# Tile-by-tile pipelining of the output projection, residual add, FFN norm, transpose and router logits

A Trainium2 kernel in raw Bass, reviewed for correctness before it was run.

## The reference

~~~python
import math
import jax
import jax.numpy as jnp
from jax import lax
import numpy as np
D_MODEL = 1024
BATCH = 1
SEQ = 256
DEPTH = 1
DEC_BATCH = 1
DEC_SEQ = 64
PAST_LEN = 512
CHUNK = 64
Q_BLOCK = 128
FOX_HD = 64
FOX_HEADS = (D_MODEL // 2) // FOX_HD
FOX_W = FOX_HEADS * FOX_HD
DIFF_HD = 64
DIFF_HEADS = (D_MODEL // 2) // (2 * DIFF_HD)
DIFF_W = DIFF_HEADS * 2 * DIFF_HD
MIX_WIDTH = FOX_W + DIFF_W
OFF_FQ = 0
OFF_FK = OFF_FQ + FOX_W
OFF_FV = OFF_FK + FOX_W
OFF_FF = OFF_FV + FOX_W
OFF_DQ = OFF_FF + FOX_HEADS
OFF_DK = OFF_DQ + DIFF_W
OFF_DV = OFF_DK + DIFF_W
IN_COLS = OFF_DV + DIFF_W
NUM_BUCKETS = 32
MAX_DISTANCE = 128
N_EXPERTS = 32
TOP_K = 4
D_FF = D_MODEL
SWIGLU_LIMIT = 7.0
SWIGLU_ALPHA = 1.702
PLE_DIM = 256
NORM_EPS = 1e-6
SUBLN_EPS = 1e-5
NEG_INF = -1e30
FORGET_BIAS_INIT = 2.0
kernel_name = "fox_diff_hybrid_moe_stream_step"
def _rmsnorm(x, g, eps=NORM_EPS):
    xf = x.astype(jnp.float32)
    y = xf * lax.rsqrt(jnp.mean(xf * xf, axis=-1, keepdims=True) + eps)
    return (y * g.astype(jnp.float32)).astype(x.dtype)
def _t5_bucket(rel):
    nb = NUM_BUCKETS // 2
    max_exact = nb // 2
    ret = jnp.where(rel > 0, nb, 0)
    n = jnp.abs(rel)
    nf = jnp.maximum(n, max_exact).astype(jnp.float32)
    large = max_exact + (jnp.log(nf / max_exact) / math.log(MAX_DISTANCE / max_exact)
                         * (nb - max_exact)).astype(jnp.int32)
    large = jnp.minimum(large, nb - 1)
    return ret + jnp.where(n < max_exact, n, large)
def _sweep_queries(block_fn, tq):
    qb = min(Q_BLOCK, tq)
    starts = jnp.arange(tq // qb, dtype=jnp.int32) * qb
    out = lax.map(lambda s: block_fn(s, qb), starts)
    out = jnp.moveaxis(out, 0, 1)
    b, nb = out.shape[0], out.shape[1]
    return out.reshape((b, nb * qb) + out.shape[3:])
def _fox_attention(q, k, v, c_q, c_k, q_pos, k_pos):
    scale = 1.0 / math.sqrt(FOX_HD)
    c_k_t = jnp.transpose(c_k, (0, 2, 1))[:, :, None, :]
    def block(start, qb):
        qblk = lax.dynamic_slice_in_dim(q, start, qb, axis=1)
        cq = lax.dynamic_slice_in_dim(c_q, start, qb, axis=1)
        qp = lax.dynamic_slice_in_dim(q_pos, start, qb)
        s = (jnp.einsum('bqhd,bkhd->bhqk', qblk, k).astype(jnp.float32) * scale
             + jnp.transpose(cq, (0, 2, 1))[..., None] - c_k_t)
        s = jnp.where(k_pos[None, :] <= qp[:, None], s, NEG_INF)
        p = jax.nn.softmax(s, axis=-1)
        return jnp.einsum('bhqk,bkhd->bqhd', p.astype(v.dtype), v)
    return _sweep_queries(block, q.shape[1])
def _diff_attention(q, k, v, q_pos, k_pos, rel_table, lam):
    scale = 1.0 / math.sqrt(DIFF_HD)
    def block(start, qb):
        qblk = lax.dynamic_slice_in_dim(q, start, qb, axis=1)
        qp = lax.dynamic_slice_in_dim(q_pos, start, qb)
        s = jnp.einsum('bqhmd,bkhmd->bhmqk', qblk, k).astype(jnp.float32) * scale
        bias = rel_table[_t5_bucket(k_pos[None, :] - qp[:, None])]
        s = s + jnp.transpose(bias, (2, 0, 1))[None, :, None].astype(jnp.float32)
        visible = (k_pos[None, :] // CHUNK) <= (qp[:, None] // CHUNK)
        s = jnp.where(visible, s, NEG_INF)
        a = jax.nn.softmax(s, axis=-1)
        w = a[:, :, 0] - lam * a[:, :, 1]
        return jnp.einsum('bhqk,bkhe->bqhe', w.astype(v.dtype), v)
    return _sweep_queries(block, q.shape[1])
def _moe(h, w_r, b_r, w_gate, b_gate, w_up, b_up, w_down, b_down):
    b, t, d = h.shape
    hf = h.reshape(b * t, d)
    logits = (hf @ w_r + b_r).astype(jnp.float32)
    top_v, top_i = lax.top_k(logits, TOP_K)
    top_w = jax.nn.softmax(top_v, axis=-1)
    combine = jnp.sum(jax.nn.one_hot(top_i, N_EXPERTS, dtype=jnp.float32) * top_w[..., None], axis=1)
    def expert(acc, xs):
        wg, bg, wu, bu, wd, bd, c = xs
        g = jnp.minimum(hf @ wg + bg, SWIGLU_LIMIT)
        u = jnp.clip(hf @ wu + bu, -SWIGLU_LIMIT, SWIGLU_LIMIT)
        y = ((u + 1.0) * (g * jax.nn.sigmoid(SWIGLU_ALPHA * g))) @ wd + bd
        return acc + c[:, None].astype(y.dtype) * y, None
    y, _ = lax.scan(expert, jnp.zeros_like(hf),
                    (w_gate, b_gate, w_up, b_up, w_down, b_down, combine.T))
    return y.reshape(b, t, d)
def _layer(x, p_i, past, lw, lambda_init):
    (g_mix, w_in, b_forget, diff_lambda, diff_subln_g, rel_table, w_o, g_ffn,
     w_r, b_r, w_gate, b_gate, w_up, b_up, w_down, b_down, g_ple, w_ple_gate, w_ple_proj) = lw
    pk_f, pv_f, plogf, pk_d, pv_d = past
    b, t, _ = x.shape
    past_len = pk_f.shape[1]
    h = _rmsnorm(x, g_mix)
    u = h @ w_in
    fq = u[..., OFF_FQ:OFF_FK].reshape(b, t, FOX_HEADS, FOX_HD)
    fk = u[..., OFF_FK:OFF_FV].reshape(b, t, FOX_HEADS, FOX_HD)
    fv = u[..., OFF_FV:OFF_FF].reshape(b, t, FOX_HEADS, FOX_HD)
    logf = jax.nn.log_sigmoid((u[..., OFF_FF:OFF_DQ] + b_forget).astype(jnp.float32))
    dq = u[..., OFF_DQ:OFF_DK].reshape(b, t, DIFF_HEADS, 2, DIFF_HD)
    dk = u[..., OFF_DK:OFF_DV].reshape(b, t, DIFF_HEADS, 2, DIFF_HD)
    dv = u[..., OFF_DV:IN_COLS].reshape(b, t, DIFF_HEADS, 2 * DIFF_HD)
    k_pos = jnp.arange(past_len + t, dtype=jnp.int32)
    q_pos = past_len + jnp.arange(t, dtype=jnp.int32)
    kf_all = jnp.concatenate([pk_f, fk], axis=1)
    vf_all = jnp.concatenate([pv_f, fv], axis=1)
    c_all = jnp.cumsum(jnp.concatenate([plogf.astype(jnp.float32), logf], axis=1), axis=1)
    o_f = _fox_attention(fq, kf_all, vf_all, c_all[:, past_len:], c_all, q_pos, k_pos)
    dl = diff_lambda.astype(jnp.float32)
    lam = jnp.exp(jnp.sum(dl[0] * dl[1])) - jnp.exp(jnp.sum(dl[2] * dl[3])) + lambda_init
    kd_all = jnp.concatenate([pk_d, dk], axis=1)
    vd_all = jnp.concatenate([pv_d, dv], axis=1)
    o_d = _diff_attention(dq, kd_all, vd_all, q_pos, k_pos, rel_table, lam)
    o_d = _rmsnorm(o_d, diff_subln_g, SUBLN_EPS) * (1.0 - lambda_init)
    mixed = jnp.concatenate([o_f.reshape(b, t, FOX_W), o_d.reshape(b, t, DIFF_W)], axis=-1)
    x = x + mixed @ w_o
    x = x + _moe(_rmsnorm(x, g_ffn), w_r, b_r, w_gate, b_gate, w_up, b_up, w_down, b_down)
    x = x + (p_i @ w_ple_proj) * jax.nn.sigmoid(_rmsnorm(x, g_ple) @ w_ple_gate)
    return x, (fk, fv, logf.astype(x.dtype), dk, dv)
def setup_inputs(seed: int = 0) -> dict:
    key = jax.random.key(seed)
    ks = iter(jax.random.split(key, 40))
    f32 = jnp.float32
    def nrm(shape, scale=1.0):
        return jax.random.normal(next(ks), shape, f32) * scale
    inp = {}
    inp["x_prompt"] = nrm((BATCH, SEQ, D_MODEL))
    inp["x_sample"] = nrm((DEC_BATCH, DEC_SEQ, D_MODEL))
    inp["p_prompt"] = nrm((DEPTH, BATCH, SEQ, PLE_DIM))
    inp["p_sample"] = nrm((DEPTH, DEC_BATCH, DEC_SEQ, PLE_DIM))
    inp["cache_fox_k"] = nrm((DEPTH, DEC_BATCH, PAST_LEN, FOX_HEADS, FOX_HD))
    inp["cache_fox_v"] = nrm((DEPTH, DEC_BATCH, PAST_LEN, FOX_HEADS, FOX_HD))
    inp["cache_fox_logf"] = jax.nn.log_sigmoid(FORGET_BIAS_INIT + nrm((DEPTH, DEC_BATCH, PAST_LEN, FOX_HEADS)))
    inp["cache_diff_k"] = nrm((DEPTH, DEC_BATCH, PAST_LEN, DIFF_HEADS, 2, DIFF_HD))
    inp["cache_diff_v"] = nrm((DEPTH, DEC_BATCH, PAST_LEN, DIFF_HEADS, 2 * DIFF_HD))
    inp["g_mix"] = 1.0 + nrm((DEPTH, D_MODEL), 0.02)
    inp["w_in"] = nrm((DEPTH, D_MODEL, IN_COLS), D_MODEL ** -0.5)
    inp["b_forget"] = FORGET_BIAS_INIT + nrm((DEPTH, FOX_HEADS), 0.1)
    inp["diff_lambda"] = nrm((DEPTH, 4, DIFF_HD), 0.1)
    inp["diff_subln_g"] = 1.0 + nrm((DEPTH, 2 * DIFF_HD), 0.02)
    inp["rel_bias_table"] = nrm((NUM_BUCKETS, DIFF_HEADS), 0.1)
    inp["w_o"] = nrm((DEPTH, MIX_WIDTH, D_MODEL), MIX_WIDTH ** -0.5)
    inp["g_ffn"] = 1.0 + nrm((DEPTH, D_MODEL), 0.02)
    inp["w_router"] = nrm((DEPTH, D_MODEL, N_EXPERTS), D_MODEL ** -0.5)
    inp["b_router"] = nrm((DEPTH, N_EXPERTS), 0.01)
    inp["w_gate"] = nrm((DEPTH, N_EXPERTS, D_MODEL, D_FF), D_MODEL ** -0.5)
    inp["b_gate"] = nrm((DEPTH, N_EXPERTS, D_FF), 0.01)
    inp["w_up"] = nrm((DEPTH, N_EXPERTS, D_MODEL, D_FF), D_MODEL ** -0.5)
    inp["b_up"] = nrm((DEPTH, N_EXPERTS, D_FF), 0.01)
    inp["w_down"] = nrm((DEPTH, N_EXPERTS, D_FF, D_MODEL), D_FF ** -0.5)
    inp["b_down"] = nrm((DEPTH, N_EXPERTS, D_MODEL), 0.01)
    inp["g_ple"] = 1.0 + nrm((DEPTH, D_MODEL), 0.02)
    inp["w_ple_gate"] = nrm((DEPTH, D_MODEL, D_MODEL), D_MODEL ** -0.5)
    inp["w_ple_proj"] = nrm((DEPTH, PLE_DIM, D_MODEL), PLE_DIM ** -0.5)
    inp["g_final"] = 1.0 + nrm((D_MODEL,), 0.02)
    return inp
def reference(x_prompt, x_sample, p_prompt, p_sample,
              cache_fox_k, cache_fox_v, cache_fox_logf, cache_diff_k, cache_diff_v,
              g_mix, w_in, b_forget, diff_lambda, diff_subln_g, rel_bias_table, w_o,
              g_ffn, w_router, b_router, w_gate, b_gate, w_up, b_up, w_down, b_down,
              g_ple, w_ple_gate, w_ple_proj, g_final):
    bp = x_prompt.shape[0]
    dt = x_prompt.dtype
    empty_past = (jnp.zeros((bp, 0, FOX_HEADS, FOX_HD), dt),
                  jnp.zeros((bp, 0, FOX_HEADS, FOX_HD), dt),
                  jnp.zeros((bp, 0, FOX_HEADS), dt),
                  jnp.zeros((bp, 0, DIFF_HEADS, 2, DIFF_HD), dt),
                  jnp.zeros((bp, 0, DIFF_HEADS, 2 * DIFF_HD), dt))
    xp, xs = x_prompt, x_sample
    rows_p = [[] for _ in range(5)]
    rows_s = [[] for _ in range(5)]
    for i in range(DEPTH):
        lambda_init = 0.8 - 0.6 * math.exp(-0.3 * i)
        lw = (g_mix[i], w_in[i], b_forget[i], diff_lambda[i], diff_subln_g[i], rel_bias_table,
              w_o[i], g_ffn[i], w_router[i], b_router[i], w_gate[i], b_gate[i], w_up[i], b_up[i],
              w_down[i], b_down[i], g_ple[i], w_ple_gate[i], w_ple_proj[i])
        xp, new_p = _layer(xp, p_prompt[i], empty_past, lw, lambda_init)
        past_s = (cache_fox_k[i], cache_fox_v[i], cache_fox_logf[i], cache_diff_k[i], cache_diff_v[i])
        xs, new_s = _layer(xs, p_sample[i], past_s, lw, lambda_init)
        for j in range(5):
            rows_p[j].append(new_p[j])
            rows_s[j].append(new_s[j])
    y_prompt = _rmsnorm(xp, g_final)
    y_sample = _rmsnorm(xs, g_final)
    return (y_prompt, y_sample,
            jnp.stack(rows_p[0]), jnp.stack(rows_p[1]), jnp.stack(rows_p[2]),
            jnp.stack(rows_p[3]), jnp.stack(rows_p[4]),
            jnp.stack(rows_s[0]), jnp.stack(rows_s[1]), jnp.stack(rows_s[2]),
            jnp.stack(rows_s[3]), jnp.stack(rows_s[4]))
_drawn_inputs = setup_inputs
def setup_inputs(seed=0):
    import zlib
    import numpy as np
    out = dict(_drawn_inputs(seed))
    spreads = {}
    factors = {'b_gate': 8.0, 'b_up': 8.0, 'b_down': 8.0, 'g_ple': 44.966, 'g_final': 7.454}
    for name, (base, spread) in spreads.items():
        noise = np.random.default_rng([zlib.crc32(name.encode()), seed]).standard_normal(out[name].shape)
        drawn = base * np.exp(spread * noise) if base else spread * noise
        out[name] = jnp.asarray(drawn.astype(out[name].dtype))
    for name, factor in factors.items():
        out[name] = (out[name] * factor).astype(out[name].dtype)
    return out
~~~

## The kernel before

This version passed the check below.

Parts that the change does not touch are left out, as marked.

~~~python
from contextlib import ExitStack
import math
import numpy as np
import concourse.bass as bass
from concourse import mybir
F32 = mybir.dt.float32
F32R = mybir.dt.float32r
I32 = mybir.dt.int32
U32 = mybir.dt.uint32
ALU = mybir.AluOpType
ACT = mybir.ActivationFunctionType
AXX = mybir.AxisListType.X
P = 128
D = 1024
DC = D // P
SEQ, DEC, PAST = 256, 64, 512
NTOK = SEQ + DEC
ROWS = [128, 128, 64]
COL = [64, 192, 0]
NT = 3
FH, HD = 8, 64
DH = 4
GW = 512
CHUNK = 64
OFF_FF = 3 * GW
IN_COLS = 6 * GW + FH
NEG = -1e30
SCALE = 1.0 / math.sqrt(HD)
LAMBDA_INIT = 0.8 - 0.6 * math.exp(-0.3 * 0)
EPS, SUB_EPS = 1e-6, 1e-5
NE, TOPK = 32, 4
LIMIT, ALPHA = 7.0, 1.702
PLE = 256
NB, MAXD = 32, 128
KEYS = PAST + NTOK
SLOTS = 64
RUNS = NTOK // SLOTS
EXTRA = NTOK * TOPK // (SLOTS + 1) + 1
ITEMS = NE + EXTRA
COLS = ITEMS + 2
FAR = 4096
RING = 6
PPI = 6
HALF = 4
WB = 4
HP = HALF * 512
SC = [(0, 128), (128, 384), (384, 960)]
SW = 960
BC = [(512, 640), (384, 640), (0, 576)]
BW = 640
# ... lines 51 to 64 left out
def build(nc, A, O):
    ctx = ExitStack()
    with ctx:
        def sb(name, shape, dt=F32):
            return ctx.enter_context(nc.sbuf_tensor(name, shape, dt))
        def sem(name):
            return ctx.enter_context(nc.semaphore(name))
        ps = ctx.enter_context(nc.psum_tensor("ps", [P, 8, 512], F32))
        psf = ps[:, :, :].rearrange("p b n -> p (b n)")
        with nc.sbuf_tensor("ring", [P, RING, DC * 512], F32) as ring:
            pass
        wl = [sb(f"wl{slot}", [P, DC * 512], F32R) for slot in range(RING)]
        with nc.sbuf_tensor("early", [P, 2, DC * 512], F32) as early:
            pass
        wh = sb("wh", [P, WB, HP], F32R)
        X = sb("X", [P, NT, D])
        H = sb("H", [P, NT, D])
        with nc.sbuf_tensor("hT", [P, DC, NTOK], F32) as hT:
# ... lines 83 to 86 left out
        area = sb("area", [P, 9216])
        def piece(slot):
            return ring[:, slot, :].rearrange("p (c n) -> p c n", c=DC)
        qT = [area[:, x * 1280:(x + 1) * 1280].rearrange("p (m n) -> p m n", m=4) for x in range(2)]
# ... lines 91 to 101 left out
        S = ring[:, 1, 0:4 * SW].rearrange("p (b n) -> p b n", b=4)
# ... lines 103 to 106 left out
        CT = ring[0:FH, 5, 3072:3072 + KEYS]
# ... lines 108 to 126 left out
        L = cut(NT * NE).rearrange("p (t n) -> p t n", t=NT)
# ... lines 128 to 141 left out
        II = cut(SLOTS)
# ... lines 143 to 154 left out
        LF = sb("LF", [P, NT, FH])
        LC = sb("LC", [P, 4, FH])
# ... lines 157 to 190 left out
        yscr = nc.dram_tensor("expert_rows", [NTOK * TOPK, D], F32, kind="Internal").ap()
        rscr = nc.dram_tensor("rel_by_distance", [DH, P, 769], F32, kind="Internal").ap()
        x_in, g_in, small_in, kc_in, vc_in, ff_in, tab_in = [sem(n) for n in ("x_in", "g_in", "small_in", "kc_in", "vc_in", "ff_in", "tab_in")]
        bias_in, rel_out, rel_in, out_dma = [sem(n) for n in ("bias_in", "rel_out", "rel_in", "out_dma")]
        wpre = [sem(f"wpre{i}") for i in range(8)]
        consts = sem("consts")
        relvec = sem("relvec")
        negsel_ok = sem("negsel_ok")
        dve_seq, act_seq, pool_seq = sem("dve_seq"), sem("act_seq"), sem("pool_seq")
        sumsq, rstd_ok, rows_ok = sem("sumsq"), sem("rstd_ok"), sem("rows_ok")
        gT_ps, gT_sb = sem("gT_ps"), sem("gT_sb")
        hT_ps, hT_sb = sem("hT_ps"), sem("hT_sb")
        kc_ps, kc_sb = sem("kc_ps"), sem("kc_sb")
        ff_ps, zabs, lse, lf_ok = sem("ff_ps"), sem("zabs"), sem("lse"), sem("lf_ok")
        ct_ps, ct_sb = sem("ct_ps"), sem("ct_sb")
        u_ps, u_sb = sem("u_ps"), sem("u_sb")
        kr_ps, kr_sb = sem("kr_ps"), sem("kr_sb")
        s_ps, s_sb, exp_ok, prob_ok = sem("s_ps"), sem("s_sb"), sem("exp_ok"), sem("prob_ok")
        pt_ps, pt_sb, o_ps, o_sb = sem("pt_ps"), sem("pt_sb"), sem("o_ps"), sem("o_sb")
        sub_ss, sub_rstd, mixed_ok = sem("sub_ss"), sem("sub_rstd"), sem("mixed_ok")
        b_ps, b_sb = sem("b_ps"), sem("b_sb")
        wo_ps, x1_ok = sem("wo_ps"), sem("x1_ok")
        lg_ps, mask_ok, pos_ps, top_ok, w_exp = sem("lg_ps"), sem("mask_ok"), sem("pos_ps"), sem("top_ok"), sem("w_exp")
        y_out = sem("y_out")
        items_ok, scatter_turn = sem("items_ok"), sem("scatter_turn")
        wst = [sem(f"wst{i}") for i in range(RING)]
        wh_ok, wl_ok = sem("wh_ok"), sem("wl_ok")
        half_done = sem("half_done")
        rows_sb, sum_ps = sem("rows_sb"), sem("sum_ps")
        pick_ok, hg_ps, hg_sb = sem("pick_ok"), sem("hg_ps"), sem("hg_sb")
        tok_h, tok_ok, act_h, act_lo = sem("tok_h"), sem("tok_ok"), sem("act_h"), sem("act_lo")
        g_sb, sig_ok, up_sb, act_ok = sem("g_sb"), sem("sig_ok"), sem("up_sb"), sem("act_ok")
        y_half, y_sb, rowi_ok, y_dma, yrow_free = sem("y_half"), sem("y_sb"), sem("rowi_ok"), sem("y_dma"), sem("yrow_free")
        pair_ok, need_ok, rank_ps, table_ps = sem("pair_ok"), sem("need_ok"), sem("rank_ps"), sem("table_ps")
        bd_in, comb_ok, comb_ps, comb_sb, bd_ps = [sem(n) for n in ("bd_in", "comb_ok", "comb_ps", "comb_sb", "bd_ps")]
        tail_in = [sem(f"tail_in{i}") for i in range(4)]
        yg = [sem(f"yg{i}") for i in range(NT)]
        x2_ok, pT_ps, pT_sb, pj_ps, gt_ps, tg_ok, x3_ok = [sem(n) for n in ("x2_ok", "pT_ps", "pT_sb", "pj_ps", "gt_ps", "tg_ok", "x3_ok")]
        block = ctx.enter_context(nc.Block())
        PRE_SLOT = [0, 1, 2, 3, 4, 0, 3, 4]
        OFF_D = OFF_FF + FH
        PRE_COL = [OFF_D, OFF_D + GW, OFF_D + 2 * GW, 0, GW, 2 * GW]
        GROUPS = [4, 8, 11, 15, 19, 22]
        PRODUCTS = [(pc, m) for pc, kind in enumerate("qkvqkv") for m in range(3 if kind == "v" else 4)]
        FILL = [1, 1, 2, 1, 2, 1, 2, 1]
        FILLED = [GROUPS[2] + sum(FILL[:u]) for u in range(len(FILL) + 1)]
# ... lines 237 to 241 left out
        OUT_PRE = 10 * 16
# ... lines 243 to 245 left out
        UNITS = [(1, u // 2, u % 2) for u in range(8)] + [(0, h // 2, h % 2) for h in range(8)]
        OUTS = [(2 * i, 2 * i + 1) for i in range(DH)] + [(8 + h,) for h in range(FH)]
        OUT_OF = {u: i for i, us in enumerate(OUTS) for u in us}
        NU, NO = len(UNITS), len(OUTS)
# ... lines 250 to 271 left out
        FIRST, SECOND = (None, 0), (None, 1)
        @block.sync
        def _(sp):
# ... lines 275 to 280 left out
            def load_pre(i):
                src = w_in[:, :, PRE_COL[i]:PRE_COL[i] + GW] if i < 6 else w_o[:, :, (i - 6) * GW:(i - 5) * GW]
                sp.dma_start(piece(PRE_SLOT[i]), src).then_inc(wpre[i], 16)
            for i in range(5):
                load_pre(i)
            for x, n in enumerate(("cache_fox_v", "cache_diff_v")):
                sp.dma_start(vcache[x], A[n].rearrange(RE[n], p=P)).then_inc(vc_in, 16)
            sp.wait_ge(relvec, 1)
            sp.dma_start(rscr[:, :, 0:768], bvec.unsqueeze(1).to_broadcast([DH, P, 768])).then_inc(rel_out, 16)
            sp.wait_ge(rel_out, 16)
            skew = bass.AP(rscr.tensor, P - 1, [[768, P], [769 * P, DH], [1, BW]])
# ... lines 292 to 295 left out
            def load(e, r, slot):
                src = wexp[r // 2][bass.ds(e, 1), :, :, (r % 2) * GW:(r % 2 + 1) * GW].rearrange("a p c n -> (a p) c n") \
                    if not isinstance(e, int) else wexp[r // 2][e, :, :, (r % 2) * GW:(r % 2 + 1) * GW]
                sp.dma_start(piece(slot), src).then_inc(wst[slot], 16)
            def wait_used(i, s):
                sp.wait_ge(half_done, lin(i, 2 * PPI, 2 * s - 14))
# ... lines 302 to 306 left out
            for s in (1, 2, 5):
                load(0, s, s)
            sp.wait_ge(wo_ps, 2 * NT)
            for s in (3, 4):
                load(0, s, s)
# ... lines 312 to 333 left out
            wait_used(end, 0)
            sp.dma_start(wple[0], A["w_ple_gate"][0].rearrange("(c p) n -> p c n", p=P)[:, :, 0:GW]).then_inc(tail_in[0], 16)
            wait_used(end, 2)
            sp.dma_start(bdown, A["b_down"][0]).then_inc(bd_in, 16)
            for s in range(4, PPI):
                wait_used(end, s)
                load(e, s, s)
            sp.dma_start(wple[1], A["w_ple_gate"][0].rearrange("(c p) n -> p c n", p=P)[:, :, GW:D]).then_inc(tail_in[1], 16)
            sp.dma_start(wproj, A["w_ple_proj"][0].rearrange("(c p) n -> p c n", p=P)).then_inc(tail_in[2], 16)
            sp.dma_start(prow[:, 0:2, :], A["p_prompt"][0, 0].rearrange("(t p) n -> p t n", p=P)).then_inc(tail_in[3], 16)
            sp.dma_start(prow[0:DEC, 2, :], A["p_sample"][0, 0]).then_inc(tail_in[3], 16)
            sp.dma_start(gfin, A["g_final"].rearrange("(a n) -> a n", a=1).to_broadcast([P, D])).then_inc(tail_in[3], 16)
            sp.wait_ge(rows_ok, 4 * NT)
            sp.dma_start(O["y_prompt"][0].rearrange("(t p) n -> p t n", p=P), H[:, 0:2, :]).then_inc(y_out, 16)
            sp.dma_start(O["y_sample"][0], H[0:DEC, 2, :]).then_inc(y_out, 16)
            sp.wait_ge(y_out, 32)
        @block.gpsimd
        def _(pool):
# ... lines 352 to 361 left out
            link(g.memset(ident[:, :], 1.0))
            tri(ident[:, :], 0, P, ALU.is_equal, 0.0, 1.0).then_inc(consts, 1)
            g.memset(half[:, :], -0.5)
            link(g.memset(upto, 1.0))
# ... lines 366 to 369 left out
            g.affine_select(out=causal, in_=causal, compare_op=ALU.is_ge, fill=NEG, base=PAST,
                            pattern=[[-1, BW]], channel_multiplier=1)
            g.memset(ones[:, :], 1.0).then_inc(consts, 1)
            def power(tile, width, scale, eps, src_sem, src_n, dst_sem):
                pool.wait_ge(src_sem, src_n)
                link(g.tensor_scalar(tile, tile, scale, eps, ALU.mult, ALU.add))
                g.tensor_tensor(tile, tile, half[0:tile.shape[0], 0:width], ALU.pow).then_inc(dst_sem, 1)
            def norm_power(k, t):
                power(ss[0:ROWS[t], k, t:t + 1], 1, 1.0 / D, EPS, sumsq, NT * k + t + 1, rstd_ok)
            pool.wait_ge(consts, 2)
            for t in range(NT):
                norm_power(0, t)
# ... lines 382 to 424 left out
            for h in range(2):
# ... lines 426 to 428 left out
                if h == 0:
                    link(ins)
            ins.then_inc(consts, 1)
            pool.wait_ge(consts, 3)
            for t in range(NT):
                norm_power(1, t)
# ... lines 435 to 454 left out
        def _(act_e):
# ... lines 456 to 466 left out
            def squares(k, t):
                r = ROWS[t]
                s.activation(H[0:r, t, :], X[0:r, t, :], ACT.Square, accum_out=ss[0:r, k, t:t + 1]).then_inc(sumsq, 1)
            def evac_T(k, gi):
                for c in range(DC):
                    act_e.wait_ge(hT_ps, DC * k + c + 1)
                    s.activation(hT[:, c, :], ps[:, c, 0:NTOK], ACT.Copy, scale=gT[:, 8 * gi + c:8 * gi + c + 1]).then_inc(hT_sb, 1)
            act_e.wait_ge(x_in, 32)
            for t in range(NT):
                squares(0, t)
            s.dma_start(bf[:, :], A["b_forget"].to_broadcast([P, FH])).then_inc(small_in, 16)
            s.dma_start(dlam, A["diff_lambda"].rearrange("a b c -> a (b c)").to_broadcast([P, 4 * HD])).then_inc(small_in, 16)
            s.dma_start(subg[:, :], A["diff_subln_g"].to_broadcast([P, P])).then_inc(small_in, 16)
            s.dma_start(br[:, :], A["b_router"].to_broadcast([P, NE])).then_inc(small_in, 16)
            s.dma_start(wr[:, :, :], A["w_router"][0].rearrange("(c p) n -> p c n", p=P)).then_inc(small_in, 16)
            act_e.wait_ge(gT_sb, 1)
            evac_T(0, 0)
            act_e.wait_ge(zabs, 1)
            act_e.wait_ge(consts, 2)
            link(s.activation(z[:, 2, :], z[:, 1, :], ACT.Exp, scale=-1.0))
            s.activation(z[:, 3, :], z[:, 2, :], ACT.Ln, bias=ones[:, 0:1]).then_inc(lse, 1)
# ... lines 488 to 521 left out
            for u in range(NU + 4):
                if u < NU:
# ... lines 524 to 528 left out
                    last.then_inc(exp_ok, 1)
                if ends(u - 2) is not None:
                    evac_PT(ends(u - 2))
                if ends(u - 3) is not None:
                    evac_O(ends(u - 3))
                if u < len(FILL):
                    for i in range(FILLED[u], FILLED[u + 1]):
                        evac_product(i)
            for j, c in enumerate((4, 5, 6, 7, 0, 1, 2, 3)):
                act_e.wait_ge(hT_ps, DC + j + 1)
                s.activation(hT[:, c, :], ps[:, c, 0:NTOK], ACT.Copy).then_inc(hT_sb, 1)
            def high(st, h):
                if h == 0:
                    act_e.wait_ge(wst[st.s], lin(st.use, 16))
                if not (st.early and st.s < 2):
                    act_e.wait_ge(half_done, st.n(2, h + 1 - WB))
                s.activation(wh[:, st.buf(h), :], ring[:, st.s, h * HP:(h + 1) * HP], ACT.Copy).then_inc(wh_ok, 1)
            for k in range(2):
                for h in range(2):
                    high(Step("open", FIRST, k), h)
            for t in range(NT):
                act_e.wait_ge(x1_ok, 2 * (t + 1))
                squares(1, t)
            evac_T(2, 1)
            for t in range(NT):
                r = ROWS[t]
                act_e.wait_ge(top_ok, t + 1)
                s.activation(w4[0:r, t, :], top[0:r, t, 0:TOPK], ACT.Exp, bias=wsum[0:r, 0, t:t + 1],
                             accum_out=wsum[0:r, 1, t:t + 1]).then_inc(w_exp, 1)
            act_e.wait_ge(items_ok, 1)
            n2 = act_e.value_load(cnti[0:1, 0:1], min_val=NE - 2, max_val=ITEMS - 2)
            end = (n2, 2)
            def rows_out(st, back, parity, bank):
                act_e.wait_ge(half_done, st.n(2, 2 - 2 * back))
                if not (st.early and st.s - back < 2):
                    act_e.wait_ge(sum_ps, st.n(1, -back - 1))
                s.activation(rowbuf[:, parity, :], ps[:, bank, :], ACT.Copy).then_inc(rows_sb, 1)
            def tokens_high(i, done):
                act_e.wait_ge(hg_sb, lin(i, 1, 1))
                if done is not None:
                    act_e.wait_ge(half_done, done)
                s.activation(tok_hl[:, :, 0:SLOTS], hTe, ACT.Copy).then_inc(tok_h, 1)
# ... lines 571 to 577 left out
            def y_out_half(i, h, closing=False):
                act_e.wait_ge(sum_ps, lin(i, PPI, PPI + 3 + h - (4 if closing else 0)))
                if h == 0:
                    act_e.wait_ge(yrow_free, lin(i, 1, 1))
                s.activation(yrow[0:SLOTS, h * GW:(h + 1) * GW], ps[0:SLOTS, 6, :], ACT.Copy).then_inc(y_half, 1)
                if h == 1:
                    act_e.wait_ge(y_half, lin(i, 2, 3))
# ... lines 585 to 617 left out
            high(last, 0)
            rows_out(last, 2, 1, 0)
            high(last, 1)
            y_out_half(item(end, -2), 0)
            y_out_half(item(end, -2), 1)
            rows_out(last, 1, 0, st.bank)
            rows_out(last, 0, 1, last.bank)
            y_out_half(item(end, -1), 0, True)
            y_out_half(item(end, -1), 1, True)
            act_e.wait_ge(pT_ps, 1)
            s.activation(pT, psf[:, 0:1024].rearrange("p (c n) -> p c n", c=2)[:, :, 0:NTOK], ACT.Copy).then_inc(pT_sb, 1)
            act_e.wait_ge(x2_ok, 1)
            squares(2, 0)
            def evac_tile(t):
                r = ROWS[t]
                act_e.wait_ge(hT_ps, 3 * DC + t + 1)
                for c in range(DC):
                    ins = s.activation(hT[:, c, COL[t]:COL[t] + r], ps[:, 4 + c // 4, (c % 4) * P:(c % 4) * P + r],
                                       ACT.Copy, scale=gT[:, 16 + c:17 + c])
                ins.then_inc(hT_sb, 1)
            evac_tile(0)
            for t in range(1, NT):
                act_e.wait_ge(x2_ok, t + 1)
                squares(2, t)
            for t in range(NT):
                r = ROWS[t]
                for h in range(2):
                    act_e.wait_ge(gt_ps, 2 * t + h + 1)
                    s.activation(tsig[0:r, h * GW:(h + 1) * GW], ps[0:r, gate_bank(t) + h, :], ACT.Sigmoid).then_inc(tg_ok, 1)
                    if h == 0 and t + 1 < NT:
                        evac_tile(t + 1)
# ... lines 649 to 651 left out
        def _(pe):
            T = nc.tensor
            def mm(out, lhsT, rhs, first, last):
                return T.matmul(out, lhsT, rhs, start=first, stop=last)
            pe.wait_ge(consts, 1)
            pe.wait_ge(g_in, 16 * 3)
            T.transpose(ps[:, 7, 0:24], grow[:, :], ident[0:24, 0:24]).then_inc(gT_ps, 1)
            def rows_to_T(k, order, guard):
                for c in order:
                    guard(c)
                    for t in range(NT):
                        r = ROWS[t]
                        last = T.transpose(ps[:, c, COL[t]:COL[t] + r], H[0:r, t, c * P:(c + 1) * P], ident[0:r, 0:r])
                    last.then_inc(hT_ps, 1)
            pe.wait_ge(rows_ok, NT)
            rows_to_T(0, range(DC), lambda c: pe.wait_ge(gT_sb, 1) if c == 7 else None)
            pe.wait_ge(kc_in, 32)
            for x in range(2):
                for m in range(4):
                    pe.wait_ge(hT_sb, 4 * x + m + 1)
                    for t in range(4):
                        last = T.transpose(ps[:, 4 * x + m, t * P:(t + 1) * P], kcache[x][:, t, m * P:(m + 1) * P], ident[:, :])
# ... lines 674 to 681 left out
            def cumsums():
                pe.wait_ge(lf_ok, 1)
                pe.wait_ge(consts, 2)
                pe.wait_ge(kc_sb, 8)
                for i in range(4):
# ... lines 687 to 699 left out
            def project(i):
                pc, m = PRODUCTS[i]
                if i == 0 or PRODUCTS[i - 1][0] != pc:
                    pe.wait_ge(wpre[pc], 16)
                W = piece(PRE_SLOT[pc])
                if i < 6:
# ... lines 706 to 744 left out
            def transpose_probs(i):
# ... lines 746 to 748 left out
                B = S[:, OUTS[i][0] % 4, :]
                for j in range(3):
                    T.transpose(ps[:, 4, j * P:(j + 1) * P], B[:, j * P:(j + 1) * P], ident[:, :])
                for j in range(4):
                    T.transpose(ps[:, 5, j * DEC:(j + 1) * DEC], B[0:DEC, 384 + j * P:384 + (j + 1) * P], ident[0:DEC, 0:DEC])
                T.transpose(ps[0:DEC, 5, 4 * DEC:5 * DEC], B[0:DEC, 896:960], ident[0:DEC, 0:DEC]).then_inc(pt_ps, 1)
            def values(i):
                x, w, c0 = (1, P, i * P) if i < DH else (0, HD, (i - DH) * HD)
# ... lines 757 to 760 left out
                PT = PTs[:, i % 2, :]
# ... lines 762 to 778 left out
            for u in range(NU + 3):
# ... lines 780 to 790 left out
                if u == len(FILL):
                    new_key_rows()
                if ends(u - 3) is not None:
                    values(ends(u - 3))
                if ends(u - 2) is not None:
                    transpose_probs(ends(u - 2))
                if u < len(FILL):
                    for i in range(FILLED[u], FILLED[u + 1]):
                        project(i)
            pe.wait_ge(bias_in, 32)
            pe.wait_ge(s_sb, NU)
            for i in range(2):
                for a2 in range(2):
                    last = T.transpose(ps[:, 0 + i, a2 * P:(a2 + 1) * P], brow[:, i, a2, :], ident[:, :])
            last.then_inc(b_ps, 1)
            pe.wait_ge(o_sb, NO)
            pe.wait_ge(mixed_ok, 1)
            pe.wait_ge(b_sb, 1)
            rows_to_T(1, (4, 5, 6, 7, 0, 1, 2, 3), lambda c: None)
            for t in range(NT):
                r = ROWS[t]
                for h in range(2):
                    b = 2 * t + h
                    if b == 0:
                        pe.wait_ge(hT_sb, 2 * DC)
                        pe.wait_ge(wpre[6], 16)
                        pe.wait_ge(wpre[7], 16)
                    for c in range(DC):
                        last = mm(ps[0:r, b, :], hT[:, c, COL[t]:COL[t] + r], piece(PRE_SLOT[6 + h])[:, c, :], c == 0, c == DC - 1)
                    last.then_inc(wo_ps, 1)
            pe.wait_ge(rows_ok, 2 * NT)
            rows_to_T(2, range(DC), lambda c: None)
            pe.wait_ge(small_in, 16 * 5)
            pe.wait_ge(hT_sb, 3 * DC)
            for t in range(NT):
                r = ROWS[t]
                for c in range(DC):
                    last = mm(ps[0:r, 6, t * NE:(t + 1) * NE], hT[:, c, COL[t]:COL[t] + r], wr[:, c, :], c == 0, c == DC - 1)
            last.then_inc(lg_ps, 1)
            pe.wait_ge(mask_ok, NT)
            for t in range(NT):
                r = ROWS[t]
                for t2 in range(t):
                    mm(ps[0:r, 7, t * NE:(t + 1) * NE], ones[:, 0:r], mask[:, t2, :], t2 == 0, False)
                mm(ps[0:r, 7, t * NE:(t + 1) * NE], below[0:r, 0:r], mask[0:r, t, :], t == 0, True)
            for t in range(NT):
                r = ROWS[t]
                last = mm(ps[:, 7, NT * NE:NT * NE + 1], mask4[0:r, t, :], ones[0:r, 0:1], t == 0, t == NT - 1)
            last.then_inc(pos_ps, 1)
            pe.wait_ge(need_ok, 1)
            mm(ps[:, 6, 100:101], below[:, :], need, True, True)
            mm(ps[0:1, 6, 101:102], need, ones[:, 0:1], True, True).then_inc(rank_ps, 1)
            pe.wait_ge(pair_ok, 1)
            mm(ps[0:1, 6, 128:128 + EXTRA], eid, pairs, True, True)
# ... lines 845 to 925 left out
            for t in range(NT):
                r = ROWS[t]
                if t == 2:
                    pe.wait_ge(x1_ok, 2 * NT + 1)
                for h in range(2):
                    last = mm(ps[0:r, bd_bank(t) + h, :], combT[:, COL[t]:COL[t] + r], bdown[:, h * GW:(h + 1) * GW], True, True)
                last.then_inc(bd_ps, 1)
            pe.wait_ge(tail_in[3], 48)
            for c in range(2):
                for t in range(NT):
                    r = ROWS[t]
                    last = T.transpose(ps[:, c, COL[t]:COL[t] + r], prow[0:r, t, c * P:(c + 1) * P], ident[0:r, 0:r])
            last.then_inc(pT_ps, 1)
            pe.wait_ge(pT_sb, 1)
# ... lines 940 to 942 left out
            def tile_to_T(t):
                r = ROWS[t]
                pe.wait_ge(rows_ok, 2 * NT + t + 1)
                for c in range(DC):
                    last = T.transpose(ps[:, 4 + c // 4, (c % 4) * P:(c % 4) * P + r], H[0:r, t, c * P:(c + 1) * P], ident[0:r, 0:r])
                last.then_inc(hT_ps, 1)
            def project_ple(t):
                r = ROWS[t]
                if t > 0:
                    pe.wait_ge(x3_ok, t)
                for h in range(2):
                    for c in range(2):
                        last = mm(ps[0:r, h, :], pT[:, c, COL[t]:COL[t] + r], wproj[:, c, h * GW:(h + 1) * GW], c == 0, c == 1)
                last.then_inc(pj_ps, 1)
            project_ple(0)
            pe.wait_ge(x1_ok, 3 * NT)
            tile_to_T(0)
            for t in range(NT):
                r = ROWS[t]
                pe.wait_ge(hT_sb, 3 * DC + t + 1)
                for h in range(2):
                    for c in range(DC):
                        last = mm(ps[0:r, gate_bank(t) + h, :], hT[:, c, COL[t]:COL[t] + r], wple[h][:, c, :], c == 0, c == DC - 1)
                    last.then_inc(gt_ps, 1)
                    if h == 0 and t + 1 < NT:
                        tile_to_T(t + 1)
                    if h == 0 and t > 0:
                        project_ple(t)
        @block.vector
        def _(dve):
            V = nc.vector
            n = 0
            def link(ins):
                nonlocal n
                n += 1
                ins.then_inc(dve_seq, 1)
                dve.wait_ge(dve_seq, n)
            def scaled_rows(k, t):
                r = ROWS[t]
                dve.wait_ge(rstd_ok, NT * k + t + 1)
                return V.tensor_scalar(H[0:r, t, :], X[0:r, t, :], ss[0:r, k, t:t + 1], None, ALU.mult)
            V.memset(z[:, 0, :], 0.0)
            V.memset(LF[:, :, :], 0.0)
            dve.wait_ge(gT_ps, 1)
            V.tensor_copy(gT[:, :], ps[:, 7, 0:24]).then_inc(gT_sb, 1)
            for t in range(NT):
                scaled_rows(0, t).then_inc(rows_ok, 1)
            for g8 in range(8):
                dve.wait_ge(kc_ps, g8 + 1)
                V.tensor_copy(kT[g8 // 4][:, g8 % 4, 0:PAST], ps[:, g8, :]).then_inc(kc_sb, 1)
            dve.wait_ge(small_in, 16 * 5)
            dve.wait_ge(ff_ps, 1)
            zz = z[:, 0, :].rearrange("p (t h) -> p t h", t=NT)
# ... lines 996 to 998 left out
            link(ins)
            V.scalar_tensor_tensor(z[:, 1, :], z[:, 0, :], -1.0, z[:, 0, :], ALU.mult, ALU.max).then_inc(zabs, 1)
            dve.wait_ge(lse, 1)
            V.scalar_tensor_tensor(LF[:, :, :].rearrange("p t h -> p (t h)"), z[:, 0, :], 0.0, z[:, 3, :], ALU.min, ALU.subtract).then_inc(lf_ok, 1)
            for i in range(2):
                ins = V.tensor_tensor(dlam[:, 128 * i:128 * i + 64], dlam[:, 128 * i:128 * i + 64], dlam[:, 128 * i + 64:128 * i + 128], ALU.mult)
            link(ins)
            V.tensor_reduce(lam[:, 0:2], dlam.rearrange("p (a n) -> p a n", a=2)[:, :, 0:64], AXX, ALU.add).then_inc(zabs, 1)
            dve.wait_ge(ct_ps, 1)
            V.tensor_copy(CT[:, 0:PAST], ps[0:FH, 6, :])
# ... lines 1009 to 1066 left out
            for u in range(NU + 1):
                if u < NU:
                    scores(u)
                if u == len(FILL):
                    new_key_rows()
                if ends(u - 1) is not None:
                    weights(ends(u - 1))
                if u == 13:
                    dve.wait_ge(o_sb, DH)
                    for t in range(NT):
                        r = ROWS[t]
                        for hh in range(DH):
                            v = H[0:r, t, GW + hh * P:GW + (hh + 1) * P]
                            ins = V.scalar_tensor_tensor(hT[0:r, 2 * t + hh // 2, hh % 2 * P:(hh % 2 + 1) * P], v, 1.0, v, ALU.mult, ALU.mult,
                                                         accum_out=ssd[0:r, t, hh:hh + 1])
                        ins.then_inc(sub_ss, 1)
            dve.wait_ge(sub_rstd, NT)
            for t in range(NT):
                r = ROWS[t]
                for hh in range(DH):
                    v = H[0:r, t, GW + hh * P:GW + (hh + 1) * P]
                    ins = V.scalar_tensor_tensor(v, v, ssd[0:r, t, hh:hh + 1], subg[0:r, :], ALU.mult, ALU.mult)
            ins.then_inc(mixed_ok, 1)
            dve.wait_ge(b_ps, 1)
            V.tensor_copy(bT[:, :, :], ps[:, 0:2, 0:256]).then_inc(b_sb, 1)
            def low(st, h):
                dve.wait_ge(wh_ok, st.n(2, h + 1))
                half_piece = slice(h * HP, (h + 1) * HP)
                V.tensor_tensor(wl[st.s][:, half_piece], ring[:, st.s, half_piece], wh[:, st.buf(h), :].bitcast(F32),
                                ALU.subtract).then_inc(wl_ok, 1)
            for k in range(2):
                for h in range(2):
                    low(Step("open", FIRST, k), h)
            for t in range(NT):
                r = ROWS[t]
                for h in range(2):
                    dve.wait_ge(wo_ps, 2 * t + h + 1)
                    V.tensor_tensor(X[0:r, t, h * GW:(h + 1) * GW], ps[0:r, 2 * t + h, :], X[0:r, t, h * GW:(h + 1) * GW], ALU.add).then_inc(x1_ok, 1)
            for t in range(NT):
                scaled_rows(1, t).then_inc(rows_ok, 1)
            dve.wait_ge(lg_ps, 1)
            dve.wait_ge(consts, 3)
            V.memset(first, 0.0)
            for t in range(NT):
                r = ROWS[t]
                link(V.tensor_tensor(L[0:r, t, :], ps[0:r, 6, t * NE:(t + 1) * NE], br[0:r, :], ALU.add))
                link(V.max(out=top[0:r, t, :], in_=L[0:r, t, :]))
                link(V.max_index(out=topi[0:r, t, :], in_max=top[0:r, t, :], in_values=L[0:r, t, :]))
                link(V.tensor_copy(topf[0:r, t, :], topi[0:r, t, :]))
                V.tensor_scalar(wsum[0:r, 0, t:t + 1], top[0:r, t, 0:1], -1.0, None, ALU.mult).then_inc(top_ok, 1)
                link(V.tensor_scalar(masks[0:r, 0, t, :], iota_e[0:r, :], topf[0:r, t, 0:1], None, ALU.is_equal))
                for k in range(1, TOPK):
                    ins = V.scalar_tensor_tensor(masks[0:r, k, t, :], iota_e[0:r, :], topf[0:r, t, k:k + 1], masks[0:r, k - 1, t, :], ALU.is_equal, ALU.add)
                    link(ins)
                V.tensor_copy(mask4[0:r, t, :].rearrange("p (j n) -> p j n", n=NE),
                              mask[0:r, t, :].unsqueeze(1).to_broadcast([r, RUNS - 1, NE])).then_inc(mask_ok, 1)
            dve.wait_ge(pos_ps, 1)
            V.tensor_scalar(need, ps[:, 7, NT * NE:NT * NE + 1], thr, None, ALU.is_gt).then_inc(need_ok, 1)
            dve.wait_ge(rank_ps, 1)
            link(V.tensor_copy(rank, ps[:, 6, 100:101]))
            link(V.tensor_scalar(cnti[0:1, 0:1], ps[0:1, 6, 101:102], float(NE - 2), None, ALU.add))
            V.tensor_scalar(pairs, iota_x, rank, need, ALU.is_equal, ALU.mult).then_inc(pair_ok, 1)
            dve.wait_ge(table_ps, 1)
            link(V.tensor_copy(tabf[0:1, NE:NE + EXTRA], ps[0:1, 6, 128:128 + EXTRA]))
            link(V.memset(tabf[0:1, NE + EXTRA:COLS], 0.0))
            V.tensor_copy(first[:, NE:NE + EXTRA], ps[:, 6, 160:160 + EXTRA])
            V.tensor_copy(itemtab[0:1, :], tabf[0:1, :]).then_inc(items_ok, 1)
            for t in range(NT):
                r = ROWS[t]
                ins = V.scalar_tensor_tensor(posm[0:r, t, 0:NE], ps[0:r, 7, t * NE:(t + 1) * NE], 1.0, mask[0:r, t, :], ALU.add, ALU.mult)
            link(ins)
            for t in range(NT):
                r = ROWS[t]
                ins = V.tensor_scalar(posm[0:r, t, 0:NE], posm[0:r, t, 0:NE], -1.0, None, ALU.add)
            link(ins)
            for t in range(NT):
                r = ROWS[t]
                ins = V.tensor_reduce(place[0:r, t, :], masks[0:r, :, t, :].rearrange("p k e -> p e k"), AXX, ALU.add)
            link(ins)
            for t in range(NT):
                r = ROWS[t]
                V.tensor_scalar(slotv[0:r, t, 0:NE], place[0:r, t, :], -1.0, tok4[0:r, t:t + 1], ALU.mult, ALU.add)
                dve.wait_ge(w_exp, t + 1)
                link(V.reciprocal(wsum[0:r, 2, t:t + 1], wsum[0:r, 1, t:t + 1]))
# ... lines 1151 to 1169 left out
            def tokens(i):
                dve.wait_ge(hg_ps, lin(i, 1, 1))
                V.tensor_scalar(rowtab[:, bass.ds(lin(i, 1), 1)], ps[0:SLOTS, 7, 0:1], float(FAR), None, ALU.add)
                V.tensor_tensor(hTe, bank(5), wide(gT[:, 8:16]), ALU.mult).then_inc(hg_sb, 1)
            def tokens_low(i):
                dve.wait_ge(tok_h, lin(i, 1, 1))
                V.tensor_tensor(tok_hl[:, :, SLOTS:2 * SLOTS], hTe, tok_hl[:, :, 0:SLOTS].bitcast(F32), ALU.subtract).then_inc(tok_ok, 1)
            def gate_in(i, sums, chain):
                dve.wait_ge(sum_ps, sums)
                chain(V.tensor_tensor(gate, bank(3), wide(bitem[:, 0, bass.ds(lin(i, DC), DC)]), ALU.add))
                V.tensor_scalar(gate, gate, LIMIT, None, ALU.min).then_inc(g_sb, 1)
            def activations(i, sums, chain):
                dve.wait_ge(sig_ok, lin(i, 1, 1))
# ... lines 1183 to 1187 left out
                chain(V.tensor_scalar(up, up, LIMIT, -LIMIT, ALU.min, ALU.max))
                V.scalar_tensor_tensor(act, up, 1.0, gate, ALU.add, ALU.mult).then_inc(act_ok, 1)
            def act_low(i):
                dve.wait_ge(act_h, lin(i, 1, 1))
# ... lines 1192 to 1226 left out
            LINKS = 3
# ... lines 1228 to 1269 left out
            for t in range(NT):
                r = ROWS[t]
                dve.wait_ge(bd_ps, t + 1)
                V.tensor_tensor(X[0:r, t, :], psf[0:r, bd_bank(t) * 512:(bd_bank(t) + 2) * 512], X[0:r, t, :], ALU.add).then_inc(x1_ok, 1)
            dve.wait_ge(x1_ok, 3 * NT)
            def combine(t):
                r = ROWS[t]
# ... lines 1277 to 1282 left out
            def close(t):
                r = ROWS[t]
                dve.wait_ge(rstd_ok, 3 * NT + t + 1)
                V.scalar_tensor_tensor(H[0:r, t, :], X[0:r, t, :], ss[0:r, 3, t:t + 1], gfin[0:r, :], ALU.mult, ALU.mult).then_inc(rows_ok, 1)
            for t in range(NT):
                combine(t)
                scaled_rows(2, t).then_inc(rows_ok, 1)
            for t in range(NT):
                r = ROWS[t]
# ... lines 1292 to 1303 left out
RE = {"cache_fox_k": "a b (t p) h d -> p (a b t) (h d)", "cache_fox_v": "a b (t p) h d -> p (a b t) (h d)",
      "cache_diff_k": "a b (t p) h m d -> p (a b t) (h m d)", "cache_diff_v": "a b (t p) h d -> p (a b t) (h d)"}
_INS = ["x_prompt", "x_sample", "p_prompt", "p_sample", "cache_fox_k", "cache_fox_v", "cache_fox_logf", "cache_diff_k",
# ... lines 1307 to 1309 left out
_OUTS = [("y_prompt", (1, SEQ, D)), ("y_sample", (1, DEC, D)),
# ... lines 1311 to 1314 left out
_SHAPES = {"fk": (FH, HD), "fv": (FH, HD), "dk": (DH, 2, HD), "dv": (DH, 2 * HD)}
def kernel(**inputs):
# ... lines 1317 to 1320 left out
    for name in _INS:
        arr = np.ascontiguousarray(inputs[name])
        arrays["in_" + name] = arr
        ins[name] = nc.dram_tensor("in_" + name, arr.shape, F32, kind="ExternalInput").ap()
    for name, shape in _OUTS:
        outs[name] = nc.dram_tensor("out_" + name, shape, F32, kind="ExternalOutput").ap()
# ... lines 1327 to 1336 left out
~~~

## The change

The stretch from the attention output projection to expert routing used to run as whole phases over all three token tiles. It now runs one tile at a time, so that PE projects a later tile while DVE, ACT and Pool add, normalise and route an earlier one. Normalised rows are transposed into PSUM banks 6 and 7, and one DVE multiply per tile applies the `g_ffn` gain as it copies them to `hT`. Two new semaphores, `hn_ps` and `hn_sb`, order that copy. Router logits go to banks 0 to 2, and the tail's `hT_ps`/`hT_sb` bases drop by `DC`.

~~~diff
--- before.py
+++ after.py
@@ -209,8 +209,9 @@
         pt_ps, pt_sb, o_ps, o_sb = sem("pt_ps"), sem("pt_sb"), sem("o_ps"), sem("o_sb")
         sub_ss, sub_rstd, mixed_ok = sem("sub_ss"), sem("sub_rstd"), sem("mixed_ok")
         b_ps, b_sb = sem("b_ps"), sem("b_sb")
         wo_ps, x1_ok = sem("wo_ps"), sem("x1_ok")
+        hn_ps, hn_sb = sem("hn_ps"), sem("hn_sb")
         lg_ps, mask_ok, pos_ps, top_ok, w_exp = sem("lg_ps"), sem("mask_ok"), sem("pos_ps"), sem("top_ok"), sem("w_exp")
         y_out = sem("y_out")
         items_ok, scatter_turn = sem("items_ok"), sem("scatter_turn")
         wst = [sem(f"wst{i}") for i in range(RING)]
@@ -548,9 +549,8 @@
                     high(Step("open", FIRST, k), h)
             for t in range(NT):
                 act_e.wait_ge(x1_ok, 2 * (t + 1))
                 squares(1, t)
-            evac_T(2, 1)
             for t in range(NT):
                 r = ROWS[t]
                 act_e.wait_ge(top_ok, t + 1)
                 s.activation(w4[0:r, t, :], top[0:r, t, 0:TOPK], ACT.Exp, bias=wsum[0:r, 0, t:t + 1],
@@ -629,9 +629,9 @@
             act_e.wait_ge(x2_ok, 1)
             squares(2, 0)
             def evac_tile(t):
                 r = ROWS[t]
-                act_e.wait_ge(hT_ps, 3 * DC + t + 1)
+                act_e.wait_ge(hT_ps, 2 * DC + t + 1)
                 for c in range(DC):
                     ins = s.activation(hT[:, c, COL[t]:COL[t] + r], ps[:, 4 + c // 4, (c % 4) * P:(c % 4) * P + r],
                                        ACT.Copy, scale=gT[:, 16 + c:17 + c])
                 ins.then_inc(hT_sb, 1)
@@ -806,28 +806,44 @@
             pe.wait_ge(o_sb, NO)
             pe.wait_ge(mixed_ok, 1)
             pe.wait_ge(b_sb, 1)
             rows_to_T(1, (4, 5, 6, 7, 0, 1, 2, 3), lambda c: None)
-            for t in range(NT):
-                r = ROWS[t]
-                for h in range(2):
-                    b = 2 * t + h
-                    if b == 0:
-                        pe.wait_ge(hT_sb, 2 * DC)
-                        pe.wait_ge(wpre[6], 16)
-                        pe.wait_ge(wpre[7], 16)
-                    for c in range(DC):
-                        last = mm(ps[0:r, b, :], hT[:, c, COL[t]:COL[t] + r], piece(PRE_SLOT[6 + h])[:, c, :], c == 0, c == DC - 1)
-                    last.then_inc(wo_ps, 1)
-            pe.wait_ge(rows_ok, 2 * NT)
-            rows_to_T(2, range(DC), lambda c: None)
+            def project_out(t, h):
+                r = ROWS[t]
+                for c in range(DC):
+                    last = mm(ps[0:r, 2 * t + h, :], hT[:, c, COL[t]:COL[t] + r], piece(PRE_SLOT[6 + h])[:, c, :], c == 0, c == DC - 1)
+                last.then_inc(wo_ps, 1)
+            def normed_to_T(t):
+                r = ROWS[t]
+                pe.wait_ge(rows_ok, NT + t + 1)
+                if t > 0:
+                    pe.wait_ge(hn_sb, t)
+                for c in range(DC):
+                    last = T.transpose(ps[:, 6 + c // 4, (c % 4) * P:(c % 4) * P + r], H[0:r, t, c * P:(c + 1) * P], ident[0:r, 0:r])
+                last.then_inc(hn_ps, 1)
+            def logits(t):
+                r = ROWS[t]
+                pe.wait_ge(hn_sb, t + 1)
+                pe.wait_ge(x1_ok, t + 1)
+                for c in range(DC):
+                    last = mm(ps[0:r, t, 0:NE], hT[:, c, COL[t]:COL[t] + r], wr[:, c, :], c == 0, c == DC - 1)
+                last.then_inc(lg_ps, 1)
+            pe.wait_ge(hT_sb, 2 * DC)
+            pe.wait_ge(wpre[6], 16)
+            pe.wait_ge(wpre[7], 16)
+            project_out(0, 0)
+            project_out(0, 1)
+            project_out(1, 0)
+            normed_to_T(0)
+            project_out(1, 1)
             pe.wait_ge(small_in, 16 * 5)
-            pe.wait_ge(hT_sb, 3 * DC)
-            for t in range(NT):
-                r = ROWS[t]
-                for c in range(DC):
-                    last = mm(ps[0:r, 6, t * NE:(t + 1) * NE], hT[:, c, COL[t]:COL[t] + r], wr[:, c, :], c == 0, c == DC - 1)
-            last.then_inc(lg_ps, 1)
+            logits(0)
+            project_out(2, 0)
+            normed_to_T(1)
+            project_out(2, 1)
+            logits(1)
+            normed_to_T(2)
+            logits(2)
             pe.wait_ge(mask_ok, NT)
             for t in range(NT):
                 r = ROWS[t]
                 for t2 in range(t):
@@ -958,9 +974,9 @@
             pe.wait_ge(x1_ok, 3 * NT)
             tile_to_T(0)
             for t in range(NT):
                 r = ROWS[t]
-                pe.wait_ge(hT_sb, 3 * DC + t + 1)
+                pe.wait_ge(hT_sb, 2 * DC + t + 1)
                 for h in range(2):
                     for c in range(DC):
                         last = mm(ps[0:r, gate_bank(t) + h, :], hT[:, c, COL[t]:COL[t] + r], wple[h][:, c, :], c == 0, c == DC - 1)
                     last.then_inc(gt_ps, 1)
@@ -1096,21 +1112,21 @@
                                 ALU.subtract).then_inc(wl_ok, 1)
             for k in range(2):
                 for h in range(2):
                     low(Step("open", FIRST, k), h)
-            for t in range(NT):
-                r = ROWS[t]
-                for h in range(2):
-                    dve.wait_ge(wo_ps, 2 * t + h + 1)
-                    V.tensor_tensor(X[0:r, t, h * GW:(h + 1) * GW], ps[0:r, 2 * t + h, :], X[0:r, t, h * GW:(h + 1) * GW], ALU.add).then_inc(x1_ok, 1)
-            for t in range(NT):
-                scaled_rows(1, t).then_inc(rows_ok, 1)
-            dve.wait_ge(lg_ps, 1)
-            dve.wait_ge(consts, 3)
-            V.memset(first, 0.0)
-            for t in range(NT):
-                r = ROWS[t]
-                link(V.tensor_tensor(L[0:r, t, :], ps[0:r, 6, t * NE:(t + 1) * NE], br[0:r, :], ALU.add))
+            def add_out(t, h):
+                r = ROWS[t]
+                dve.wait_ge(wo_ps, 2 * t + h + 1)
+                V.tensor_tensor(X[0:r, t, h * GW:(h + 1) * GW], ps[0:r, 2 * t + h, :], X[0:r, t, h * GW:(h + 1) * GW], ALU.add).then_inc(x1_ok, 1)
+            def normed_T(t):
+                r = ROWS[t]
+                dve.wait_ge(hn_ps, t + 1)
+                V.tensor_tensor(hT[:, :, COL[t]:COL[t] + r], psf[:, 6 * 512:8 * 512].rearrange("p (c n) -> p c n", n=P)[:, :, 0:r],
+                                gT[:, 8:16].unsqueeze(2).to_broadcast([P, DC, r]), ALU.mult).then_inc(hn_sb, 1)
+            def route(t):
+                r = ROWS[t]
+                dve.wait_ge(lg_ps, t + 1)
+                link(V.tensor_tensor(L[0:r, t, :], ps[0:r, t, 0:NE], br[0:r, :], ALU.add))
                 link(V.max(out=top[0:r, t, :], in_=L[0:r, t, :]))
                 link(V.max_index(out=topi[0:r, t, :], in_max=top[0:r, t, :], in_values=L[0:r, t, :]))
                 link(V.tensor_copy(topf[0:r, t, :], topi[0:r, t, :]))
                 V.tensor_scalar(wsum[0:r, 0, t:t + 1], top[0:r, t, 0:1], -1.0, None, ALU.mult).then_inc(top_ok, 1)
@@ -1119,8 +1135,25 @@
                     ins = V.scalar_tensor_tensor(masks[0:r, k, t, :], iota_e[0:r, :], topf[0:r, t, k:k + 1], masks[0:r, k - 1, t, :], ALU.is_equal, ALU.add)
                     link(ins)
                 V.tensor_copy(mask4[0:r, t, :].rearrange("p (j n) -> p j n", n=NE),
                               mask[0:r, t, :].unsqueeze(1).to_broadcast([r, RUNS - 1, NE])).then_inc(mask_ok, 1)
+            dve.wait_ge(consts, 3)
+            V.memset(first, 0.0)
+            add_out(0, 0)
+            add_out(0, 1)
+            scaled_rows(1, 0).then_inc(rows_ok, 1)
+            add_out(1, 0)
+            normed_T(0)
+            add_out(1, 1)
+            scaled_rows(1, 1).then_inc(rows_ok, 1)
+            route(0)
+            add_out(2, 0)
+            normed_T(1)
+            add_out(2, 1)
+            route(1)
+            scaled_rows(1, 2).then_inc(rows_ok, 1)
+            normed_T(2)
+            route(2)
             dve.wait_ge(pos_ps, 1)
             V.tensor_scalar(need, ps[:, 7, NT * NE:NT * NE + 1], thr, None, ALU.is_gt).then_inc(need_ok, 1)
             dve.wait_ge(rank_ps, 1)
             link(V.tensor_copy(rank, ps[:, 6, 100:101]))
~~~

## The check

The check is the build for the chip, then a run in the instruction-level simulator with its race detector on. The run must end, and the outputs must be finite and agree with the reference within bounds. The ways it can end:

A. it passes
B. a data race: two accesses to the same memory (SBUF, PSUM or DRAM) that nothing orders, a PSUM bank conflict among them
C. a semaphore race: a wait that different increments can meet, or an increment or clear that is not ordered with a wait and can change what the wait sees
D. deadlock or hang: instructions wait on each other for ever, whether the build finds the cycle, the simulator stops, or the run times out
E. NaN or inf turns up in an output or on the way
F. wrong values: finite, but they differ from the reference by more than the check allows
G. a read of memory that was never written or still holds another tile's data, or an access out of bounds
H. the build refuses the kernel: no space, an operand or instruction that the hardware rules do not allow, or a check of the builder such as low-precision accumulation
I. the chip stops the program with an error

## The review, before the run

**Deadlock over the new interleave.**
- PE issues p(0,0), p(0,1), p(1,0), giving `wo_ps`=3, then `normed_to_T(0)` needs `rows_ok`≥4.
- DVE needs `wo_ps` 1 and 2 for tile 0, giving `x1_ok`=2. ACT `squares(1, 0)` and Pool `norm_power(1, 0)` then give `rstd_ok`=4, and `scaled_rows(1, 0)` gives `rows_ok`=4.
- `add_out(1, 0)` needs 3, which is already there. `normed_T(0)` gets `hn_ps`=1.
- PE runs p(1,1) (4), `logits(0)` (`hn_sb`≥1, `x1_ok`≥1) and p(2,0) (5). It then waits for `rows_ok`≥5.
- DVE `add_out(1, 1)` needs 4, so `x1_ok`=4 and `rows_ok`=5. `route(0)` needs `lg_ps`=1 and `add_out(2, 0)` needs 5. All are met.
- PE `normed_to_T(1)`, p(2,1) (6) and `logits(1)` meet DVE `normed_T(1)`, `add_out(2, 1)` and `route(1)`.
- `scaled_rows(1, 2)` gives 6, then tile 2 finishes in sequence. No cycle.

**`hT` is overwritten while w_o is still projecting.** `normed_T(0)` writes columns 64:192, which only p(0,*) reads. `hn_ps`=1 follows those matmuls in PE order. `normed_T(1)` writes 192:320 after p(1,1), and `normed_T(2)` writes 0:64 after p(2,1). ACT's earlier writes are ordered through `pe.wait_ge(hT_sb, 2 * DC)`. Safe.

**PSUM banks.**
- Projections keep banks 0 to 5.
- `logits(t)` reuses bank t. Its readers were add_out(0,0), (0,1) and (1,0), the first, second and third `x1_ok` increments. `pe.wait_ge(x1_ok, t + 1)` is exact.
- Banks 6 and 7 were emptied by ACT before `hT_sb`=16, and each later tile waits `hn_sb`≥t.
- During each DVE read PE writes other banks: `normed_T(0)` on 6/7 against p(1,1) on 3; `route(0)` on 0 against p(2,0) on 4; `add_out(2, 1)` on 5 against `logits(1)` on 1. The Trainium skill's PSUM page makes same-bank overlap an error; there is none.
- Position matmuls into bank 7 wait `mask_ok`≥3, after `normed_T(2)` in DVE order.
- Each logits group starts with `c == 0` in a bank with no open group.

**`H` and `X`.** `squares(1, t)` waits `x1_ok`≥2(t+1), which still means both halves of tile t, because the adds keep tile order. The chain x1_ok, sumsq, rstd_ok also covers DVE's read of its own `X` and the rewrite of ACT's scratch in `H`. PE finished reading the old `H` before projecting.

**Counts.**
- `hT_ps` and `hT_sb` stop at 16 before the tail. ACT's `evac_tile` and PE's gate loop both wait 2*DC+t+1.
- `rows_ok` reaches 6, so the tail's 2*NT+t+1 holds.
- `wo_ps` still reaches 6 for SP's reload of slots 3 and 4. `x1_ok` is 6 before the 2*NT+1 wait.
- `lg_ps` now reaches 3, and DVE waits t+1.
- Every one of these has a single incrementing engine.

**Shapes.** `psf[:, 6 * 512:8 * 512]` with n=P gives [P,8,r], matching offsets 6*512+c*128. For r=64 only written columns are read. The [P,8] gain broadcast matches `hT[:, :, COL:COL+r]`. There is one PSUM input, and a DVE read over two banks already occurs in the `bd_ps` add.

**Numerics.** The gain is the same fp32 product, formerly ACT's scale. Router matmuls and selection are unchanged. `gT[:, 8:16]` is what `evac_T(2, 1)` used.

**Least trust: the hoisted `dve.wait_ge(consts, 3)` and `V.memset(first, 0.0)`.** These now precede every add. Pool increments `consts` the third time before `norm_power(1, t)`, on which the old path already depended. It would deadlock only if an omitted Pool wait before it needed `wo_ps`≥4 or `x1_ok`; none is visible.

If `first`, `L` and the masks lie over the q/k area, that area is dead. DVE has passed `b_ps` and the `wh_ok` waits in `low`, which follow all score and value matmuls and ACT's second `hT` evacuation. An omitted user of the old `hT_sb` total is the other residue.

A 85%, B 5%, C 1%, D 4%, E 1%, F 2%, G 1%, H 1%, I 0%.

Forecast: A.

## The result

The version passed the check.

## Which parts matter

Each of these was run through the same check:

- the change without its part at lines 810 to 829 (from `for t in range(NT):`) of the kernel before: deadlocked ("DeadlockException: Deadlock detected! / simulate(): machine quiescent with 66 timeline(s) still parked — deadlock: /   core 0 I-1927: parked on DeviceAcquire { device: Engine { engine: PE, component: WAIT_STAGE }, role: OTHER, parts: DeviceParts { mask: 65535, mode: 0 } }")
- the change without its part at lines 1100 to 1123 (from `for t in range(NT):`) of the kernel before: deadlocked ("DeadlockException: Deadlock detected! / simulate(): machine quiescent with 60 timeline(s) still parked — deadlock: /   core 0 I-1903: parked on DeviceAcquire { device: Engine { engine: PE, component: WAIT_STAGE }, role: OTHER, parts: DeviceParts { mask: 65535, mode: 0 } }")

## Why

The change holds because PE and DVE were reordered together and every wait asks for a count that its producer reaches first. The two runs with a part left out show that the pairing is essential.

**New PE, old DVE (part at 1100 to 1123 left out): deadlocked.** In PE order, `normed_to_T(0)` stands after `project_out(1, 0)` and before `project_out(1, 1)`. It waits `rows_ok` ≥ 4. In the old DVE order all six residual adds stand before any `scaled_rows(1, t)`. The adds get through `wo_ps` = 3. The fourth needs `wo_ps` ≥ 4, which `project_out(1, 1)` would give. PE waits for a row behind that add, and the add waits for a product behind PE's wait. The new DVE order breaks the cycle: `scaled_rows(1, 0)` stands directly after `add_out(0, 1)`.

**Old PE, new DVE (part at 810 to 829 left out): deadlocked.** The old PE issues all six projections, then `pe.wait_ge(rows_ok, 2 * NT)`. DVE reaches `rows_ok` = 4, then stops in `normed_T(0)` at `dve.wait_ge(hn_ps, t + 1)`. Only `normed_to_T` increments `hn_ps`, and that run lacks it. `rows_ok` 5 and 6 stand behind the stopped wait. The tool text names PE in both runs but no semaphore, so both cycles are read from the code.

**`hT` rewritten in place.** `normed_T(t)` overwrites the columns that `project_out(t, 0)` and `project_out(t, 1)` read. The order follows from the data: `hn_ps` t+1 needs `rows_ok` NT+t+1, which through `rstd_ok` and `sumsq` needs `x1_ok` 2(t+1), which needs both `wo_ps` increments of tile t. Projections still in flight read other columns (64:192, 192:320 and 0:64). An output slice not limited to `COL[t]:COL[t] + r` could have destroyed input of a later tile (not run).

**Banks.** Projections use banks 0 to 5, transposes 6 and 7, and logits 0 to 2. `pe.wait_ge(x1_ok, t + 1)` counts the add that emptied bank t, since the adds of banks 0, 1 and 2 are the first three increments. `pe.wait_ge(hn_sb, t)` guards the reuse of 6 and 7 by tiles 1 and 2. The position matmuls in bank 7 follow `logits(2)`, whose `hn_sb` ≥ 3 wait means that `normed_T(2)` has read it. That wait repeats one that PE has already passed: `logits(t - 1)` stands before `normed_to_T(t)` in PE order and also waits `hn_sb` ≥ t. Without the wait in `normed_to_T`, the one in `logits` would still guard the reuse (not run).

**Counts.** Removing `rows_to_T(2, ...)` and `evac_T(2, 1)` takes `DC` from both `hT_ps` and `hT_sb`, so each stands at 16 before the tail. The waits in `evac_tile` and in PE's gate loop became `2 * DC + t + 1`. The old base of 24 would make ACT wait for 25 while `hT_ps` stood at 17, a hang (not run).

**Numbers.** The gain `gT[:, 8:16]` was ACT's scale and is now DVE's multiplier. The view with n = P gives chunk c the offset 6*512 + c*128, where PE wrote it. For tile 2, `[:, :, 0:r]` leaves out the 64 columns of each chunk that this tile did not write.

**Not settled.** No run leaves out a single wait, so which of the new waits are strictly needed was not tested. That `first` may be cleared before the adds rests on the pass, since the line that places it in memory is not printed. Whether the interleave saves time is not shown.

## On a chip

The Trainium skill's PSUM page says that two engines in one bank and quadrant at once raise an error and can corrupt data. In the lines printed for this stretch, the code keeps overlapping PE writes and DVE reads in different banks and guards each reuse with a semaphore, but no chip run is shown. Nothing shown measures speed.

## The review in hindsight

The forecast was right. The step that decided it was the trace of PE and DVE with real counts: "`normed_to_T(0)` needs `rows_ok`≥4", supplied by `scaled_rows(1, 0)` ahead of `add_out(1, 1)`. The run that restored the old DVE part deadlocked, and the counts in that trace show the cycle it would form.

The check of `hT` by column ranges was also sound, though it rested on PE order. A second reason was in the code: the normalised rows of a tile depend on both of its projections, so the overwrite cannot come early.

For bank 7 the review cited `mask_ok` and DVE order. The nearer guard is the `hn_sb` ≥ 3 wait in `logits(2)`, on PE itself. This is a detail and does not change the conclusion.

The doubt over the hoisted `dve.wait_ge(consts, 3)` and `V.memset(first, 0.0)` was reasonable, as the lines that would close it are left out above. The pass closes it as far as the simulator run goes.

## What to carry to other kernels

When a phase is split into tiles across two engines, write both instruction orders side by side and count each semaphore through the interleave: here either new order paired with the old one deadlocked. When a buffer is overwritten in place per tile, look for the data dependence that forces all its readers to finish first, and confirm that in-flight readers touch other columns. When a producer is removed from a cumulative semaphore, recount every later wait on it. In PSUM, check bank use by bank and quadrant, as the Trainium skill's PSUM page advises, not by address.
